# A change to a kernel

A Trainium2 kernel in Tile. Each change is traced through the code before it is run; then its result is given, and at the end why.

## The reference

~~~python
import jax, jax.numpy as jnp
from jax import lax
import numpy as np
D_MODEL = 1024
BATCH = 1
SEQ = 2048
DEPTH = 1
N_META = 16
ATT_HEAD_DIM = 128
ATT_HEADS = D_MODEL // ATT_HEAD_DIM
ATT_WIDTH = ATT_HEADS * ATT_HEAD_DIM
LRU_WIDTH = D_MODEL
LRU_BLOCK_DIM = 64
LRU_BLOCKS = LRU_WIDTH // LRU_BLOCK_DIM
MIX_WIDTH = ATT_WIDTH + LRU_WIDTH
IN_WIDTH = 4 * ATT_WIDTH + 2 * LRU_WIDTH
CONV_WIDTH = 4
LRU_C = 8.0
Q_BLOCK = 128
RMS_EPS = 1e-6
kernel_name = "hymba_stickbreak_rglru_hybrid"
def rmsnorm(x, g):
    xf = x.astype(jnp.float32)
    y = xf * lax.rsqrt(jnp.mean(xf * xf, axis=-1, keepdims=True) + RMS_EPS)
    return (y * g.astype(jnp.float32)).astype(x.dtype)
def stick_breaking_attention(q, k, v):
    B, T, _ = q.shape
    pad = Q_BLOCK - N_META
    Tp = T + pad
    nb = Tp // Q_BLOCK
    scale = 1.0 / np.sqrt(ATT_HEAD_DIM).astype(np.float32)
    def to_heads(t):
        t = jnp.pad(t.astype(jnp.float32), ((0, 0), (pad, 0), (0, 0)))
        return t.reshape(B, Tp, ATT_HEADS, ATT_HEAD_DIM).transpose(0, 2, 1, 3)
    qh, kh, vh = to_heads(q), to_heads(k), to_heads(v)
    q_blocks = qh.reshape(B, ATT_HEADS, nb, Q_BLOCK, ATT_HEAD_DIM).transpose(2, 0, 1, 3, 4)
    kpos = jnp.arange(Tp)
    def one_block(args):
        i, qi = args
        qpos = i * Q_BLOCK + jnp.arange(Q_BLOCK)
        mask = (kpos[None, :] < qpos[:, None]) & (kpos[None, :] >= pad)
        z = jnp.einsum('bhqd,bhkd->bhqk', qi, kh) * scale
        log_beta = jax.nn.log_sigmoid(z)
        log_1m = jnp.where(mask, log_beta - z, 0.0)
        suffix = lax.cumsum(log_1m, axis=3, reverse=True) - log_1m
        w = jnp.where(mask, jnp.exp(log_beta + suffix), 0.0)
        return jnp.einsum('bhqk,bhkd->bhqd', w, vh)
    o = lax.map(one_block, (jnp.arange(nb), q_blocks))
    o = o.transpose(1, 0, 3, 2, 4).reshape(B, Tp, ATT_WIDTH)[:, pad:]
    return o.astype(q.dtype)
def rglru_branch(x, conv_w, conv_b, gate_a_w, gate_a_b, gate_x_w, gate_x_b, lru_lambda):
    B, T, _ = x.shape
    xp = jnp.pad(x, ((0, 0), (CONV_WIDTH - 1, 0), (0, 0)))
    xc = conv_b + sum(xp[:, j:j + T] * conv_w[j] for j in range(CONV_WIDTH))
    xb = xc.reshape(B, T, LRU_BLOCKS, LRU_BLOCK_DIM)
    r = jax.nn.sigmoid(jnp.einsum('btni,nij->btnj', xb, gate_a_w).reshape(B, T, LRU_WIDTH) + gate_a_b)
    i = jax.nn.sigmoid(jnp.einsum('btni,nij->btnj', xb, gate_x_w).reshape(B, T, LRU_WIDTH) + gate_x_b)
    log_a = (LRU_C * r.astype(jnp.float32)) * jax.nn.log_sigmoid(lru_lambda.astype(jnp.float32))
    a = jnp.exp(log_a)
    b = jnp.sqrt(-jnp.expm1(2.0 * log_a)) * (i * xc).astype(jnp.float32)
    def combine(left, right):
        a1, b1 = left
        a2, b2 = right
        return a1 * a2, a2 * b1 + b2
    _, h = lax.associative_scan(combine, (a, b), axis=1)
    return h.astype(x.dtype)
def hybrid_layer(h, pre_g, post_g, w_in, w_out, att_out_g, lru_out_g, conv_w, conv_b,
                 gate_a_w, gate_a_b, gate_x_w, gate_x_b, lru_lambda):
    u = rmsnorm(h, pre_g)
    p = u @ w_in
    A = ATT_WIDTH
    q, k, v, g_att, x_lru, g_lru = jnp.split(p, [A, 2 * A, 3 * A, 4 * A, 4 * A + LRU_WIDTH], axis=-1)
    att = rmsnorm(stick_breaking_attention(q, k, v), att_out_g) * jax.nn.silu(g_att)
    lru = rglru_branch(x_lru, conv_w, conv_b, gate_a_w, gate_a_b, gate_x_w, gate_x_b, lru_lambda)
    lru = rmsnorm(lru, lru_out_g) * jax.nn.silu(g_lru)
    y = jnp.concatenate([att, lru], axis=-1) @ w_out
    return h + rmsnorm(y, post_g)
def setup_inputs(seed: int = 0) -> dict:
    key = jax.random.key(seed)
    ks = jax.random.split(key, 16)
    f32 = jnp.float32
    x = jax.random.normal(ks[0], (BATCH, SEQ, D_MODEL), f32)
    meta_tokens = jax.random.normal(ks[1], (N_META, D_MODEL), f32)
    pre_g = 1.0 + 0.02 * jax.random.normal(ks[2], (DEPTH, D_MODEL), f32)
    post_g = 1.0 + 0.02 * jax.random.normal(ks[3], (DEPTH, D_MODEL), f32)
    w_in = jax.random.normal(ks[4], (DEPTH, D_MODEL, IN_WIDTH), f32) * D_MODEL ** -0.5
    w_out = jax.random.normal(ks[5], (DEPTH, MIX_WIDTH, D_MODEL), f32) * MIX_WIDTH ** -0.5
    att_out_g = 1.0 + 0.02 * jax.random.normal(ks[6], (DEPTH, ATT_WIDTH), f32)
    lru_out_g = 1.0 + 0.02 * jax.random.normal(ks[7], (DEPTH, LRU_WIDTH), f32)
    conv_w = jax.random.normal(ks[8], (DEPTH, CONV_WIDTH, LRU_WIDTH), f32) * CONV_WIDTH ** -0.5
    conv_b = 0.1 * jax.random.normal(ks[9], (DEPTH, LRU_WIDTH), f32)
    gate_a_w = jax.random.normal(ks[10], (DEPTH, LRU_BLOCKS, LRU_BLOCK_DIM, LRU_BLOCK_DIM), f32) * LRU_BLOCK_DIM ** -0.5
    gate_a_b = 0.1 * jax.random.normal(ks[11], (DEPTH, LRU_WIDTH), f32)
    gate_x_w = jax.random.normal(ks[12], (DEPTH, LRU_BLOCKS, LRU_BLOCK_DIM, LRU_BLOCK_DIM), f32) * LRU_BLOCK_DIM ** -0.5
    gate_x_b = 0.1 * jax.random.normal(ks[13], (DEPTH, LRU_WIDTH), f32)
    a_c = jax.random.uniform(ks[14], (DEPTH, LRU_WIDTH), f32, 0.9, 0.999)
    a0 = a_c ** (1.0 / LRU_C)
    lru_lambda = jnp.log(a0) - jnp.log1p(-a0)
    return {"x": x, "meta_tokens": meta_tokens, "pre_g": pre_g, "post_g": post_g,
            "w_in": w_in, "w_out": w_out, "att_out_g": att_out_g, "lru_out_g": lru_out_g,
            "conv_w": conv_w, "conv_b": conv_b, "gate_a_w": gate_a_w, "gate_a_b": gate_a_b,
            "gate_x_w": gate_x_w, "gate_x_b": gate_x_b, "lru_lambda": lru_lambda}
def reference(x, meta_tokens, pre_g, post_g, w_in, w_out, att_out_g, lru_out_g, conv_w, conv_b,
              gate_a_w, gate_a_b, gate_x_w, gate_x_b, lru_lambda):
    B = x.shape[0]
    meta = jnp.broadcast_to(meta_tokens.astype(x.dtype)[None], (B, N_META, D_MODEL))
    h = jnp.concatenate([meta, x], axis=1)
    for l in range(DEPTH):
        h = hybrid_layer(h, pre_g[l], post_g[l], w_in[l], w_out[l], att_out_g[l], lru_out_g[l],
                         conv_w[l], conv_b[l], gate_a_w[l], gate_a_b[l], gate_x_w[l], gate_x_b[l],
                         lru_lambda[l])
    return h[:, N_META:]
_drawn_inputs = setup_inputs
def setup_inputs(seed=0):
    import zlib
    import numpy as np
    out = dict(_drawn_inputs(seed))
    spreads = {}
    factors = {'pre_g': 2.768,
     'post_g': 4.242,
     'att_out_g': 5.473,
     'lru_out_g': 5.939,
     'gate_a_b': 5.026,
     'gate_x_b': 3.06}
    for name, (base, spread) in spreads.items():
        noise = np.random.default_rng([zlib.crc32(name.encode()), seed]).standard_normal(out[name].shape)
        drawn = base * np.exp(spread * noise) if base else spread * noise
        out[name] = __import__('jax').numpy.asarray(drawn.astype(out[name].dtype))
    for name, factor in factors.items():
        out[name] = (out[name] * factor).astype(out[name].dtype)
    return out
~~~

## The kernel

This version passes the check below. Parts that the changes do not touch are left out, as marked.

~~~python
# ... lines 1 to 3 stand in the diff
from concourse import mybir
from concourse.masks import make_identity
F32 = mybir.dt.float32
F32R = mybir.dt.float32r
F16 = mybir.dt.float16
AF = mybir.ActivationFunctionType
ALU = mybir.AluOpType
AX = mybir.AxisListType
PSUM = bass.MemoryType.PSUM
DRAM = bass.MemoryType.DRAM
BF16 = mybir.dt.bfloat16
P = 128
D = 1024
KT = D // P
NM = 16
S = 2048
T = NM + S
H = 8
NQ = S // P
# ... lines 23 to 27 left out
VSC = 2.0 ** -21
WS = 16384.0
NB = 1 + 2 * NQ
CW, CB, GAB, GXB, LAM, LRG, ATG = 0, 32, 40, 48, 56, 64, 72
NPP = 80
# ... lines 33 to 41 left out
def segments(n):
    cols = NM + P * n
    m = -(-cols // 1024)
    base, extra = divmod(n, m)
    sizes = [base] * m
    for j in range(extra):
        sizes[m - 1 - j] += 1
    out, b = [], 0
    for j, s in enumerate(sizes):
        out.append((b, s, j == 0))
        b += s
    return out[::-1]
def hybrid_layer(nc, tc, I, out):
    import contextlib
    act, dve, pool, pe, sp = nc.scalar, nc.vector, nc.gpsimd, nc.tensor, nc.sync
# ... lines 57 to 59 left out
    dram = es.enter_context(tc.tile_pool(name="scratch", bufs=1, space=DRAM))
    al_d = [dram.tile([KT, P, 512], F32, name=f"al_d{g}") for g in range(4)]
    aa_d = [dram.tile([KT, P, 512], F32, name=f"aa_d{g}") for g in range(4)]
    yl_d = dram.tile([S, D], F32, name="yl_d")
    const = es.enter_context(tc.tile_pool(name="const", bufs=1))
    pp = const.tile([P, NPP], F32, name="pp")
# ... lines 66 to 70 left out
    nsp = const.tile([P, KT], F32, name="nsp")
    nsp_m = const.tile([P, KT], F32, name="nsp_m")
    nsp_m2 = const.tile([P, KT], F32, name="nsp_m2")
    rl = const.tile([P, NQ], F32, name="rl")
    ra = const.tile([P, NQ], F32, name="ra")
    acc_l = const.tile([P, S], F32, name="acc_l")
    acc_a = const.tile([P, S], F32, name="acc_a")
    prm = lambda base, j: pp[:, base + j:base + j + 1]
    kp = es.enter_context(tc.tile_pool(name="kqv", bufs=1))
    sg = es.enter_context(tc.tile_pool(name="seg", bufs=2))
    op = es.enter_context(tc.tile_pool(name="o", bufs=2))
    sm = es.enter_context(tc.tile_pool(name="small", bufs=4))
    psz = es.enter_context(tc.tile_pool(name="psz", bufs=2, space=PSUM))
    pso = es.enter_context(tc.tile_pool(name="pso", bufs=1, space=PSUM))
    p1 = contextlib.ExitStack()
    up = p1.enter_context(tc.tile_pool(name="u", bufs=1))
    wp = p1.enter_context(tc.tile_pool(name="w", bufs=2))
    st = p1.enter_context(tc.tile_pool(name="stage", bufs=4))
    p2 = contextlib.ExitStack()
    rp = p2.enter_context(tc.tile_pool(name="rows", bufs=4, side="right"))
    sl = p2.enter_context(tc.tile_pool(name="lstage", bufs=1, side="right"))
    psm = p1.enter_context(tc.tile_pool(name="psm", bufs=2, space=PSUM))
# ... lines 93 to 95 left out
    def frow():
        return sg.tile([P, 1040], F32, name="row", bufs=5)
    def row():
        return rp.tile([P, 1036], F32, name="lrow")
    def stage(tag):
        return (st if tag == "sa" else sl).tile([P, 512], F32, name=tag, bufs=2)
    def load_w(col, home=None, raw=None):
        if raw is None:
            raw = wp.tile([P, KT, P], F32, name="wraw", bufs=1)
        else:
            raw = raw[:, :D].rearrange("p (k c) -> p k c", k=KT)
        if home is None:
            wH = wp.tile([P, KT, P], F16, name="wH", bufs=3)
            wL = wp.tile([P, KT, P], F16, name="wL", bufs=3)
        else:
            wH, wL = (home.bitcast(F16)[:, x * D:(x + 1) * D].rearrange("p (k c) -> p k c", k=KT) for x in range(2))
        sp.dma_start(out=raw, in_=I["w_in"][col])
        m = sm.tile([P, 4], F32, name="wm", bufs=6)
# ... lines 114 to 119 stand in the diff
        dve.tensor_scalar(out=m[:, 1:2], in0=m[:, 1:2], scalar1=1e-30, scalar2=2.0 ** -W_EXP, op0=ALU.max, op1=ALU.mult)
        dve.tensor_scalar(out=m[:, 1:2].bitcast(I32), in0=m[:, 1:2].bitcast(I32), scalar1=0x7F800000, scalar2=None,
                          op0=ALU.bitwise_and)
        dve.reciprocal(out=m[:, 3:4], in_=m[:, 1:2])
# ... lines 124 to 131 stand in the diff
        for kt in range(KT):
            for a, b in ((wH, uH), (wH, uL), (wL, uH)):
# ... lines 134 to 140 stand in the diff
        return t
    def norm_tile(src, rows, t0):
        xt = frow()
        x2 = sg.tile([P, 1024], F32, name="w") if t0 // P % 2 else sg.tile([P, 1024], F32, name="wT", bufs=3)
        sp.dma_start(out=xt[:rows, :D], in_=src)
        ss = sm.tile([P, 1], F32, name="ss")
        act.activation(out=x2[:rows, :D], in_=xt[:rows, :D], func=AF.Square, accum_out=ss[:rows])
        act.activation(out=ss[:rows], in_=ss[:rows], func=AF.Sqrt, bias=eps[:rows], scale=1.0 / D)
        dve.reciprocal(out=ss[:rows], in_=ss[:rows])
        pool.tensor_tensor(out=xt[:rows, :D], in0=xt[:rows, :D], in1=pgt[:rows], op=ALU.mult)
        xh, xl = x2.bitcast(F16)[:, :D], x2.bitcast(F16)[:, D:2 * D]
# ... lines 152 to 154 left out
        if t0 < PE_T:
# ... lines 156 to 159 left out
            act.copy(out=uH[:, :, t0:t0 + rows], in_=z[:, 0, :, :rows])
            dve.tensor_copy(out=uL[:, :, t0:t0 + rows], in_=z[:, 1, :, :rows])
            return
        sp.dma_start_transpose(uH[:, :, t0:t0 + rows], xh[:rows])
        sp.dma_start_transpose(uL[:, :, t0:t0 + rows], xl[:rows])
    KV_CH = [(0, 144), (144, 384), (528, 512), (1040, 512), (1552, 512)]
    kqv = {}
# ... lines 167 to 187 stand in the diff
            kqv["vl"] = sm.tile([P, len(KV_CH)], F32, name="vl", bufs=2)
            kqv["vu"] = unscale(w, 1.0 / VSC)
        v = kqv["v"]
        c0, n = KV_CH[j]
        a = kp.tile([P, 1040], F32, name="va")
        if j == 0:
# ... lines 194 to 200 stand in the diff
        t = stage("sv").bitcast(F16).rearrange("p (x c) -> p x c", x=2)
        act.copy(out=t[:, 0, :n], in_=d)
        dve.tensor_tensor(out=t[:, 1, :n], in0=d, in1=t[:, 0, :n], op=ALU.subtract)
        o = 0
        if j == 0:
            tm = sm.tile([P, P], F16, name="tm", bufs=1)
            pool.memset(tm[:, 3 * NM:], 0.0)
            for x, y in enumerate((0, 0, 1)):
                dve.tensor_copy(out=tm[:, x * NM:(x + 1) * NM], in_=t[:, y, 0:NM])
            sp.dma_start_transpose(v[:, 0:1, :], tm)
            o = NM
        b0, nb = (c0 + o - NM) // P, (n - o) // P
        dve.tensor_scalar(out=kqv["vb"][:, b0:b0 + nb].unsqueeze(2),
                          in0=a[:, 1 + o:1 + n].rearrange("p (b c) -> p b c", c=P)[:, :, P - 1:P],
                          scalar1=kqv["vu"], scalar2=None, op0=ALU.mult)
        for x in range(2):
            sp.dma_start_transpose(v[:, 1 + x * NQ + b0:1 + x * NQ + b0 + nb, :], t[:, x, o:n])
    def z_scale(wq, wk):
# ... lines 219 to 274 stand in the diff
        dve.scalar_tensor_tensor(out=g[:, :n], in0=ps[:, :n], scalar=w, in1=g[:, :n], op0=ALU.mult, op1=ALU.mult)
        return g
    def att_out(h, g, o, vsc):
        cs = slice(g * 512, (g + 1) * 512)
        ot = op.tile([P, 512], F32, name="ot")
        for i in range(4):
            c = slice(i * P, (i + 1) * P)
            act.activation(out=ot[:, c], in_=o[:, c], func=AF.Identity, scale=vsc,
                           bias=kqv["vb"][:, 4 * g + i:4 * g + i + 1])
        sq = op.tile([P, 512], F32, name="sq", bufs=1)
        act.activation(out=sq, in_=ot, func=AF.Square)
        if h == 0:
            pool.tensor_scalar(out=acc_a[:, cs], in0=sq, scalar1=1.0, scalar2=0.0, op0=ALU.mult, op1=ALU.add)
        else:
            pool.tensor_tensor(out=acc_a[:, cs], in0=acc_a[:, cs], in1=sq, op=ALU.add)
# ... lines 290 to 301 stand in the diff
    X_CH = split_chunks(HT, 3)
    def decay():
        lam = pp[:, LAM:LAM + KT]
        y = sm.tile([P, KT], F32, name="y", bufs=1)
        s2 = sm.tile([P, KT], F32, name="s2", bufs=1)
        pol = sm.tile([P, KT], F32, name="pol", bufs=1)
        dve.scalar_tensor_tensor(out=y, in0=lam, scalar=-1.0, in1=lam, op0=ALU.mult, op1=ALU.min)
        act.activation(out=y, in_=y, func=AF.Exp)
        dve.tensor_scalar(out=s2, in0=y, scalar1=2.0, scalar2=None, op0=ALU.add)
# ... lines 311 to 320 left out
        dve.scalar_tensor_tensor(out=nsp, in0=pol, scalar=2.0, in1=y, op0=ALU.mult, op1=ALU.add)
        dve.tensor_scalar(out=nsp, in0=nsp, scalar1=8.0, scalar2=None, op0=ALU.mult)
        dve.tensor_scalar(out=nsp_m, in0=nsp, scalar1=-1.0, scalar2=None, op0=ALU.mult)
        dve.tensor_scalar(out=nsp_m2, in0=nsp, scalar1=-2.0, scalar2=None, op0=ALU.mult)
    def lru_gates_w(c):
        raw = sl.tile([P, 2, P], F32, name="graw", bufs=1)
        gH = sl.tile([P, 2, P], F32R, name="gH", bufs=1)
        gL = sl.tile([P, 2, P], F32R, name="gL", bufs=1)
        sp.dma_start(out=raw, in_=I["gates"][c])
# ... lines 330 to 336 stand in the diff
            if half == 0:
                pool.memset(xs[0][:, 0:3], 0.0)
# ... lines 339 to 400 stand in the diff
                n = min(512 - a, HT - o)
                dve.scalar_tensor_tensor(out=gt[:, a:a + n], in0=hs[half][:, o:o + n], scalar=prm(LRG, c),
                                         in1=gt[:, a:a + n], op0=ALU.mult, op1=ALU.mult)
                a += n
            sp.dma_start(out=al_d[g][c], in_=gt)
    def inv_rms(acc, i0, n, dst, home, pt):
        for g in range(i0, i0 + n, 4):
            b3 = home().bitcast(BF16)
            a = acc[:, g * P:g * P + 512]
            for x in range(3):
                part = b3[:, x * 512:(x + 1) * 512]
                act.copy(out=part, in_=a)
                if x < 2:
                    dve.tensor_tensor(out=a, in0=a, in1=part, op=ALU.subtract)
            for i in range(4):
                for x in range(3):
                    pe.matmul(out=pt[:, g + i:g + i + 1], lhsT=b3[:, x * 512 + i * P:x * 512 + (i + 1) * P], rhs=onesb[:, 0:1],
                              start=(x == 0), stop=(x == 2))
        s = slice(i0, i0 + n)
        act.activation(out=dst[:, s], in_=pt[:, s], func=AF.Sqrt, bias=eps, scale=1.0 / D)
        dve.reciprocal(out=dst[:, s], in_=dst[:, s])
    sp.dma_start(out=pp, in_=I["pp"])
# ... lines 423 to 427 left out
    sp.dma_start(out=pgt, in_=I["pre_g"])
    dve.tensor_reduce(out=gm[:, 0:1], in_=pgt, axis=AX.X, op=ALU.max, apply_absolute_value=True)
    dve.tensor_scalar(out=gm[:, 0:1], in0=gm[:, 0:1], scalar1=1e-15, scalar2=2.0 ** -U_EXP, op0=ALU.max, op1=ALU.mult)
    dve.tensor_scalar(out=ius.bitcast(I32), in0=gm[:, 0:1].bitcast(I32), scalar1=0x7F800000, scalar2=None,
                      op0=ALU.bitwise_and)
    dve.reciprocal(out=gm[:, 3:4], in_=ius)
    pool.tensor_scalar(out=pgt, in0=pgt, scalar1=gm[:, 3:4], scalar2=0.0, op0=ALU.mult, op1=ALU.add)
# ... lines 435 to 449 stand in the diff
    norm_tile(I["meta"], NM, 0)
    done, xdone, xs = 0, 0, []
    for j, (c0, n) in enumerate(KV_CH):
        while NM + P * done < c0 + n:
            norm_tile(I["x"][done * P:(done + 1) * P, :], P, NM + P * done)
            if done < 3:
                prefetch(row() if done == 2 else None, None if done == 2 else row())
            done += 1
        if j == 4:
            gw = lru_gates_w(0)
            hs = lru_mix(0, xs[:1], gw)
        if j == 0:
            wk = take("k0")
        elif j == 1:
            wv, wq, wx = take("v0"), take("q0"), take("xl0")
# ... lines 465 to 476 left out
    def load_wo(half, homes, c0=0, c1=KT):
        ws = []
        for c in range(c0, c1):
            raw = lw["ar"].tile([P, D], F32, name="araw")
            wH, wL = homes(c)
            sp.dma_start(out=raw, in_=I["w_out"][half * D + c * P:half * D + (c + 1) * P, :])
            act.copy(out=wH, in_=raw)
            dve.tensor_tensor(out=wL, in0=raw, in1=wH, op=ALU.subtract)
            ws.append((wH, wL))
        return ws
    lw = {}
    def load_early():
        lw["ar"] = es.enter_context(tc.tile_pool(name="ar", bufs=3, side="right"))
# ... lines 490 to 567 stand in the diff
    psy = es.enter_context(tc.tile_pool(name="psy", bufs=3, space=PSUM))
    def home_wo(c):
        pool = lw["wo"] if c < 2 else wo
        return tuple(pool.tile([P, D], F32R, name=f"wo{x}{c}") for x in "HL")
    def home_att(c):
        if c == 0:
            return tuple(kp.tile([P, D], F32R, name=n) for n in ("kH", "kL"))
        if c == 1:
            return tuple(kp.tile([P, D], F32R, name=n) for n in ("qH", "qL"))
# ... lines 577 to 582 left out
            return tuple(sg.tile([P, D], F32R, name="wT", bufs=3) for _ in range(2))
        return home_wo((8, 9, 0)[c - 5])
    def out_proj(src, tt, ws):
        raw = lw["ar"].tile([P, KT, P], F32, name="araw")
# ... lines 587 to 589 left out
        sp.dma_start(out=raw, in_=src[g][:, :, o * P:(o + 1) * P].rearrange("c p t -> p c t"))
        act.copy(out=aH, in_=raw)
        dve.tensor_tensor(out=aL, in0=raw, in1=aH, op=ALU.subtract)
        for half in range(2):
            ps = psy.tile([P, 512], F32, name="y")
            cs = slice(512 * half, 512 * half + 512)
            k = 0
            for c in range(KT):
                wH, wL = ws[c]
# ... lines 599 to 606 left out
        gt = op.tile([P, 512], F32, name="ot")
        for i in range(12 if g == 2 else 12, 4 * g + 4):
            attend(i, zs, o)
        ot = att_out(H - 1, g, o, vsc)
        att_gate(H - 1, g, None, None, ot, gt)
    for tt in range(NQ):
        for half, cs, ps in out_proj(al_d, tt, ws):
# ... lines 614 to 618 left out
    sp.dma_start(out=pg[:, :D], in_=I["post_g"])
    for tt in range(NQ):
        rs = slice(tt * P, (tt + 1) * P)
# ... lines 622 to 624 left out
        sp.dma_start(out=yl[:, :D], in_=yl_d[rs, :])
        sp.dma_start(out=xt[:, :D], in_=I["x"][rs, :])
        ss = sm.tile([P, 2], F32, name="ss")
        for half, cs, ps in out_proj(aa_d, tt, ws):
# ... lines 629 to 635 left out
        for half in range(2):
# ... lines 637 to 645 left out
    pp = np.concatenate([cw] + [col(f[n][0]) for n in ("conv_b", "gate_a_b", "gate_x_b", "lru_lambda",
                                                       "lru_out_g", "att_out_g")], axis=1)
    ga, gx = (f[n][0].reshape(KT, 2, 64, 64) for n in ("gate_a_w", "gate_x_w"))
    g = np.stack([np.concatenate([ga[:, 0], gx[:, 0]], axis=2), np.concatenate([gx[:, 1], ga[:, 1]], axis=2)], axis=2)
    gates = np.concatenate([g, g], axis=1)
# ... lines 651 to 675 left out
~~~

## The check

Each version is built for the chip and then run in the instruction-level simulator with its race detector on. The run must end, and the outputs must be finite and agree with the reference within bounds. A version can fail by a data race, a semaphore race, a deadlock, NaN or inf, wrong values, a read of memory that it has not written, or a refusal by the build. The simulator fills memory that was never written with NaN and refuses most reads of bytes that still belong to an earlier tile. Tile gives a tile its slot at its first write; tiles of one tag take their slots in the order in which the code first writes them, while other ready work may be reordered; a deadlock over slots is found when the kernel is built.

## Change 1, to the kernel above

~~~diff
--- before.py
+++ after.py
@@ -1,3 +1,4 @@
+import heapq
 import numpy as np
 import concourse.bass as bass
 import concourse.tile as tile
@@ -114,6 +115,7 @@
         dve.tensor_reduce(out=m[:, 0:1], in_=raw, axis=AX.XY, op=ALU.max, apply_absolute_value=True)
         dg = sm.tile([P, P], BF16, name="dg", bufs=1)
         dve.tensor_scalar(out=dg, in0=identb, scalar1=m[:, 0:1], scalar2=None, op0=ALU.mult)
+        yield
         ps = psm.tile([P, 512], F32, name="mm")
         pe.matmul(out=ps[:, :P], lhsT=onesb, rhs=dg, start=True, stop=True)
         dve.tensor_reduce(out=m[:, 1:2], in_=ps[:, :P], axis=AX.X, op=ALU.max)
@@ -124,8 +126,12 @@
         dve.tensor_scalar(out=m[:, 2:3], in0=m[:, 1:2], scalar1=ius, scalar2=None, op0=ALU.mult)
         act.activation(out=wH, in_=raw, func=AF.Copy, scale=m[:, 3:4])
         dve.scalar_tensor_tensor(out=wL, in0=raw, scalar=m[:, 3:4], in1=wH, op0=ALU.mult, op1=ALU.subtract)
-        return wH, wL, m[:, 2:3]
+        yield wH, wL, m[:, 2:3]
     def proj(w, c0, n):
+        for ps in proj_steps(w, c0, n):
+            pass
+        return ps
+    def proj_steps(w, c0, n):
         wH, wL, _ = w
         ps = psm.tile([P, 512], F32, name="mm")
         k = 0
@@ -134,7 +140,7 @@
                 pe.matmul(out=ps[:, :n], lhsT=a[:, kt, :], rhs=b[:, kt, c0:c0 + n],
                           start=(k == 0), stop=(k == 3 * KT - 1))
                 k += 1
-        return ps
+            yield ps
     def unscale(w, f):
         t = sm.tile([P, 1], F32, name="us", bufs=6)
         dve.tensor_scalar(out=t, in0=w[2], scalar1=f, scalar2=None, op0=ALU.mult)
@@ -167,21 +173,21 @@
     def pair(ps, n, hi, lo):
         act.activation(out=hi, in_=ps[:, :n], func=AF.Copy, scale=PSC)
         dve.scalar_tensor_tensor(out=lo, in0=ps[:, :n], scalar=PSC, in1=hi, op0=ALU.mult, op1=ALU.subtract)
-    def k_chunk(h, w, j):
+    def k_chunk(h, w, j, ps=None):
         if j == 0:
             kqv["kH"] = kp.tile([P, T], F16, name="kH")
             kqv["kL"] = kp.tile([P, T], F16, name="kL")
         c0, n = KV_CH[j]
-        pair(proj(w, c0, n), n, kqv["kH"][:, c0:c0 + n], kqv["kL"][:, c0:c0 + n])
-    def q_chunk(h, w, j):
+        pair(ps or proj(w, c0, n), n, kqv["kH"][:, c0:c0 + n], kqv["kL"][:, c0:c0 + n])
+    def q_chunk(h, w, j, ps=None):
         if j == 0:
             kqv["qH"] = kp.tile([P, S], F16, name="qH")
             kqv["qL"] = kp.tile([P, S], F16, name="qL")
         c0, n = KV_CH[j]
         if j == 0:
             c0, n = NM, n - NM
-        pair(proj(w, c0, n), n, kqv["qH"][:, c0 - NM:c0 - NM + n], kqv["qL"][:, c0 - NM:c0 - NM + n])
-    def v_chunk(h, w, j):
+        pair(ps or proj(w, c0, n), n, kqv["qH"][:, c0 - NM:c0 - NM + n], kqv["qL"][:, c0 - NM:c0 - NM + n])
+    def v_chunk(h, w, j, ps=None):
         if j == 0:
             kqv["v"] = kp.tile([P, NB, P], F16, name="v")
             kqv["vb"] = sm.tile([P, NQ], F32, name="vb", bufs=2)
@@ -194,7 +200,7 @@
             pool.memset(a[:, 0:1], 0.0)
         else:
             dve.tensor_copy(out=a[:, 0:1], in_=kqv["vl"][:, j - 1:j])
-        act.activation(out=a[:, 1:n + 1], in_=proj(w, c0, n)[:, :n], func=AF.Copy, scale=VSC)
+        act.activation(out=a[:, 1:n + 1], in_=(ps or proj(w, c0, n))[:, :n], func=AF.Copy, scale=VSC)
         dve.tensor_copy(out=kqv["vl"][:, j:j + 1], in_=a[:, n:n + 1])
         d = a[:, 520:520 + n]
         pool.tensor_tensor(out=d, in0=a[:, 0:n], in1=a[:, 1:n + 1], op=ALU.subtract)
@@ -219,56 +225,68 @@
         t = sm.tile([P, 1], F32, name="zs", bufs=2)
         dve.tensor_scalar(out=t, in0=wq[2], scalar1=wk[2], scalar2=-SCALE / PSC ** 2, op0=ALU.mult, op1=ALU.mult)
         return t
-    def attend(i, zs, o):
-        kH, kL, qH, qL, v = (kqv[n] for n in ("kH", "kL", "qH", "qL", "v"))
-        qs = slice(i * P, i * P + P)
-        ocol = slice((i % 4) * P, (i % 4) * P + P)
-        segs = segments(i + 1)
-        prev = None
-        for si, (b0, nb, meta) in enumerate(segs):
-            s0 = 0 if meta else NM + P * b0
-            m0 = NM if meta else 0
-            L = P * nb + m0
-            parts = 1 if L <= 512 else 2
-            n = L // parts
-            z = psz.tile([P, 2, 512], F32, name="z")
-            for a in range(parts):
-                c = slice(s0 + a * n, s0 + (a + 1) * n)
+    class Seg:
+        def __init__(self, i, si, b0, nb, meta, n):
+            self.i, self.si, self.b0, self.nb, self.meta, self.last = i, si, b0, nb, meta, si == n - 1
+            self.m0 = NM if meta else 0
+            self.s0 = 0 if meta else NM + P * b0
+            self.L = P * nb + self.m0
+        def scores(self):
+            kH, kL, qH, qL = (kqv[n] for n in ("kH", "kL", "qH", "qL"))
+            qs = slice(self.i * P, self.i * P + P)
+            self.parts = 1 if self.L <= 512 else 2
+            n = self.n = self.L // self.parts
+            self.z = z = psz.tile([P, 2, 512], F32, name="z")
+            for a in range(self.parts):
+                c = slice(self.s0 + a * n, self.s0 + (a + 1) * n)
                 for x, (l, r) in enumerate(((qH, kH), (qH, kL), (qL, kH))):
                     pe.matmul(out=z[:, a, :n], lhsT=l[:, qs], rhs=r[:, c], start=(x == 0), stop=(x == 2))
-            om = frow()
-            act.activation(out=om[:, :L].rearrange("p (a c) -> p a c", a=parts), in_=z[:, :parts, :n], func=AF.Sigmoid,
-                           scale=zs)
-            if si == 0:
+        def products(self, zs, prev):
+            L, nb, m0, om = self.L, self.nb, self.m0, frow()
+            act.activation(out=om[:, :L].rearrange("p (a c) -> p a c", a=self.parts), in_=self.z[:, :self.parts, :self.n],
+                           func=AF.Sigmoid, scale=zs)
+            if self.si == 0:
                 pool.affine_select(out=om[:, L - P:L], in_=om[:, L - P:L], pattern=[[-1, P]],
                                    compare_op=ALU.is_gt, fill=1.0, base=0, channel_multiplier=1)
             dve.tensor_tensor_scan(out=om[:, 0:L][:, ::-1], data0=om[:, 0:L][:, ::-1], data1=om[:, 0:L][:, ::-1],
-                                   initial=WS if si == 0 else prev, op0=ALU.mult, op1=ALU.bypass)
-            prev = om[:, 0:1]
-            nt = 2 * nb + (1 if meta else 0)
+                                   initial=WS if self.si == 0 else prev, op0=ALU.mult, op1=ALU.bypass)
+            nt = 2 * nb + (1 if self.meta else 0)
             w = sg.tile([P, 16 * P], F16, name="w", bufs=2)
-            r0 = P if meta else 0
+            r0 = P if self.meta else 0
             hi, lo = w[:, r0:r0 + nb * P], w[:, r0 + nb * P:r0 + 2 * nb * P]
-            if meta:
+            if self.meta:
                 pool.memset(w[:, 3 * NM:P], 0.0)
                 mv = w[:, 0:4 * NM].rearrange("p (x c) -> p x c", c=2 * NM)
                 act.copy(out=mv[:, :, 0:NM], in_=om[:, 0:NM].unsqueeze(1).broadcast_to([P, 2, NM]))
                 dve.tensor_tensor(out=w[:, NM:2 * NM], in0=om[:, 0:NM], in1=w[:, 0:NM], op=ALU.subtract)
             act.copy(out=hi, in_=om[:, m0:L])
             dve.tensor_tensor(out=lo, in0=om[:, m0:L], in1=hi, op=ALU.subtract)
-            wT = sg.tile([P, 16, P], F16, name="wT", bufs=3)
-            sp.dma_start_transpose(wT[:, :nt, :], w[:, :nt * P])
+            self.wT = sg.tile([P, 16, P], F16, name="wT", bufs=3)
+            sp.dma_start_transpose(self.wT[:, :nt, :], w[:, :nt * P])
+            self.t0 = nt - 2 * nb
+            return om[:, 0:1]
+        def output(self, o):
+            v, wT, nb, b0 = kqv["v"], self.wT, self.nb, self.b0
             prods = []
-            if meta:
+            if self.meta:
                 prods.append((v[:, 0, :], wT[:, 0, :]))
-            t0 = nt - 2 * nb
             for b in range(nb):
                 vH, vL = v[:, 1 + b0 + b, :], v[:, 1 + NQ + b0 + b, :]
-                tH, tL = wT[:, t0 + b, :], wT[:, t0 + nb + b, :]
+                tH, tL = wT[:, self.t0 + b, :], wT[:, self.t0 + nb + b, :]
                 prods += [(vH, tH), (vH, tL), (vL, tH)]
+            c = slice((self.i % 4) * P, (self.i % 4) * P + P)
             for x, (l, r) in enumerate(prods):
-                pe.matmul(out=o[:, ocol], lhsT=l, rhs=r, start=(si == 0 and x == 0),
-                          stop=(si == len(segs) - 1 and x == len(prods) - 1))
+                pe.matmul(out=o[:, c], lhsT=l, rhs=r, start=(self.si == 0 and x == 0),
+                          stop=(self.last and x == len(prods) - 1))
+    def tile_segs(i):
+        segs = segments(i + 1)
+        return [Seg(i, si, *t, len(segs)) for si, t in enumerate(segs)]
+    def attend(i, zs, o):
+        prev = None
+        for sg_ in tile_segs(i):
+            sg_.scores()
+            prev = sg_.products(zs, prev)
+            sg_.output(o)
     def silu(ps, n, w, tag):
         g = stage(tag)
         act.activation(out=g[:, :n], in_=ps[:, :n], func=AF.Sigmoid, scale=w)
@@ -290,12 +308,12 @@
         return ot
     def att_gate_early(h, g, w, us):
         sp.dma_start(out=aa_d[g][h], in_=silu(proj(w, NM + 512 * g, 512), 512, us, "sa"))
-    def att_gate(h, g, w, us, ot, gt=None):
+    def att_gate(h, g, w, us, ot, gt=None, ps=None):
         if w is None:
             gt = gt or stage("sa")
             sp.dma_start(out=gt, in_=aa_d[g][h])
         else:
-            gt = silu(proj(w, NM + 512 * g, 512), 512, us, "sa")
+            gt = silu(ps or proj(w, NM + 512 * g, 512), 512, us, "sa")
         dve.scalar_tensor_tensor(out=gt, in0=ot, scalar=prm(ATG, h), in1=gt, op0=ALU.mult, op1=ALU.mult)
         sp.dma_start(out=aa_d[g][h], in_=gt)
     HT = T // 2
@@ -330,7 +348,7 @@
         act.copy(out=gH, in_=raw)
         dve.tensor_tensor(out=gL, in0=raw, in1=gH, op=ALU.subtract)
         return gH, gL
-    def lru_x(c, m, w, us, xs):
+    def lru_x(c, m, w, us, xs, ps=None):
         half, j = divmod(m, 3)
         if j == 0:
             xs.append(row())
@@ -339,62 +357,80 @@
             else:
                 dve.tensor_copy(out=xs[1][:, 0:3], in_=xs[0][:, HT:HT + 3])
         a, n = X_CH[j]
-        ps = proj(w, half * HT + a, n)
+        ps = ps or proj(w, half * HT + a, n)
         act.activation(out=xs[half][:, 3 + a:3 + a + n], in_=ps[:, :n], func=AF.Copy, scale=us)
-    def lru_mix(c, xs, gw, left=None):
-        xcs, rs, ss = [], [], []
-        for xl in xs:
-            xc = row()
+    class Mix:
+        def __init__(self, c, xs, gw, left=None):
+            self.c, self.xs, self.gw, self.left, self.xcs, self.rs, self.cs = c, xs, gw, left, [], [], {}
+        def conv(self, m):
+            c, xl, xc = self.c, self.xs[m], row()
+            self.xcs.append(xc)
             dve.tensor_scalar(out=xc[:, :HT], in0=xl[:, 0:HT], scalar1=prm(CW, 4 * c), scalar2=prm(CB, c),
                               op0=ALU.mult, op1=ALU.add)
             for j in range(1, 4):
                 dve.scalar_tensor_tensor(out=xc[:, :HT], in0=xl[:, j:j + HT], scalar=prm(CW, 4 * c + j),
                                          in1=xc[:, :HT], op0=ALU.mult, op1=ALU.add)
-            R = frow()
-            for a, n in X_CH:
-                gH, gL = gw
-                for blk in range(2):
-                    own, oth = (slice(0, 64), slice(64, P))[::1 - 2 * blk]
-                    cs = sl.tile([P, X_CH[0][1]], F32R, name=f"cs{blk}", bufs=1)
-                    act.copy(out=cs[own, :n], in_=xc[own, a:a + n])
-                    dve.tensor_tensor(out=cs[oth, :n], in0=xc[own, a:a + n], in1=cs[own, :n], op=ALU.subtract)
-                    ps = psm.tile([P, 512], F32, name="gg", bufs=1)
-                    pe.matmul(out=ps[:, :n], lhsT=gH[:, blk, :], rhs=cs[:, :n], start=True, stop=False)
-                    pe.matmul(out=ps[:, :n], lhsT=gL[:, blk, :], rhs=cs[:, :n], start=False, stop=True)
-                    act.activation(out=R[own, a:a + n], in_=ps[own, :n], func=AF.Sigmoid, bias=pp[own, GAB + c:GAB + c + 1])
-                    act.activation(out=xl[own, a:a + n], in_=ps[oth, :n], func=AF.Sigmoid, bias=pp[oth, GXB + c:GXB + c + 1])
-            pool.tensor_tensor(out=xc[:, :HT], in0=xc[:, :HT], in1=xl[:, :HT], op=ALU.mult)
-            xcs.append(xc)
-            rs.append(R)
-        for R in rs:
-            s = frow()
-            act.activation(out=s[:, :HT], in_=R[:, :HT], func=AF.Tanh, scale=nsp[:, c:c + 1])
-            ss.append(s)
-        for xl, R, s in zip(xs, rs, ss):
-            act.activation(out=xl[:, :HT], in_=R[:, :HT], func=AF.Exp, scale=nsp_m[:, c:c + 1])
-            act.activation(out=R[:, :HT], in_=R[:, :HT], func=AF.Exp, scale=nsp_m2[:, c:c + 1])
-            dve.scalar_tensor_tensor(out=s[:, :HT], in0=R[:, :HT], scalar=1.0, in1=s[:, :HT], op0=ALU.add, op1=ALU.mult)
-        for s in ss:
-            act.activation(out=s[:, :HT], in_=s[:, :HT], func=AF.Sqrt)
-        for a_t, xc, s in zip(xs, xcs, ss):
-            half = 0 if left is None else 1
-            pool.tensor_tensor(out=xc[:, :HT], in0=xc[:, :HT], in1=s[:, :HT], op=ALU.mult)
-            init = left[:, HT - 1:HT] if half else 0.0
-            left = xc
-            dve.tensor_tensor_scan(out=xc[:, :HT], data0=a_t[:, :HT], data1=xc[:, :HT], initial=init,
-                                   op0=ALU.mult, op1=ALU.add)
-            act.activation(out=s[:, :HT], in_=xc[:, :HT], func=AF.Square)
-            lo = 0 if half else NM
-            dst = acc_l[:, half * HT + lo - NM:half * HT + HT - NM]
-            if c == 0:
-                pool.tensor_scalar(out=dst, in0=s[:, lo:HT], scalar1=1.0, scalar2=0.0, op0=ALU.mult, op1=ALU.add)
-            else:
-                pool.tensor_tensor(out=dst, in0=dst, in1=s[:, lo:HT], op=ALU.add)
-        return xcs
-    def lru_gate(c, w, us, hs):
-        for g in range(4):
+        def gate_in(self, m, k):
+            (a, n), blk = X_CH[k // 2], k % 2
+            own, oth = (slice(0, 64), slice(64, P))[::1 - 2 * blk]
+            xc = self.xcs[m]
+            self.cs[m, k] = cs = sl.tile([P, X_CH[0][1]], F32R, name=f"cs{blk}", bufs=1)
+            act.copy(out=cs[own, :n], in_=xc[own, a:a + n])
+            dve.tensor_tensor(out=cs[oth, :n], in0=xc[own, a:a + n], in1=cs[own, :n], op=ALU.subtract)
+        def gate_out(self, m, k):
+            (a, n), blk, c = X_CH[k // 2], k % 2, self.c
+            own, oth = (slice(0, 64), slice(64, P))[::1 - 2 * blk]
+            if k == 0:
+                self.rs.append(frow())
+            cs, R, xl = self.cs.pop((m, k)), self.rs[m], self.xs[m]
+            gH, gL = self.gw
+            ps = psm.tile([P, 512], F32, name="gg", bufs=1)
+            pe.matmul(out=ps[:, :n], lhsT=gH[:, blk, :], rhs=cs[:, :n], start=True, stop=False)
+            pe.matmul(out=ps[:, :n], lhsT=gL[:, blk, :], rhs=cs[:, :n], start=False, stop=True)
+            act.activation(out=R[own, a:a + n], in_=ps[own, :n], func=AF.Sigmoid, bias=pp[own, GAB + c:GAB + c + 1])
+            act.activation(out=xl[own, a:a + n], in_=ps[oth, :n], func=AF.Sigmoid, bias=pp[oth, GXB + c:GXB + c + 1])
+            if k == 5:
+                xc = self.xcs[m]
+                pool.tensor_tensor(out=xc[:, :HT], in0=xc[:, :HT], in1=xl[:, :HT], op=ALU.mult)
+        def ends(self):
+            c, ss, left = self.c, [], self.left
+            for R in self.rs:
+                s = frow()
+                act.activation(out=s[:, :HT], in_=R[:, :HT], func=AF.Tanh, scale=nsp[:, c:c + 1])
+                ss.append(s)
+            for xl, R, s in zip(self.xs, self.rs, ss):
+                act.activation(out=xl[:, :HT], in_=R[:, :HT], func=AF.Exp, scale=nsp_m[:, c:c + 1])
+                act.activation(out=R[:, :HT], in_=R[:, :HT], func=AF.Exp, scale=nsp_m2[:, c:c + 1])
+                dve.scalar_tensor_tensor(out=s[:, :HT], in0=R[:, :HT], scalar=1.0, in1=s[:, :HT], op0=ALU.add, op1=ALU.mult)
+            for s in ss:
+                act.activation(out=s[:, :HT], in_=s[:, :HT], func=AF.Sqrt)
+            for a_t, xc, s in zip(self.xs, self.xcs, ss):
+                half = 0 if left is None else 1
+                pool.tensor_tensor(out=xc[:, :HT], in0=xc[:, :HT], in1=s[:, :HT], op=ALU.mult)
+                init = left[:, HT - 1:HT] if half else 0.0
+                left = xc
+                dve.tensor_tensor_scan(out=xc[:, :HT], data0=a_t[:, :HT], data1=xc[:, :HT], initial=init,
+                                       op0=ALU.mult, op1=ALU.add)
+                act.activation(out=s[:, :HT], in_=xc[:, :HT], func=AF.Square)
+                lo = 0 if half else NM
+                dst = acc_l[:, half * HT + lo - NM:half * HT + HT - NM]
+                if c == 0:
+                    pool.tensor_scalar(out=dst, in0=s[:, lo:HT], scalar1=1.0, scalar2=0.0, op0=ALU.mult, op1=ALU.add)
+                else:
+                    pool.tensor_tensor(out=dst, in0=dst, in1=s[:, lo:HT], op=ALU.add)
+            return self.xcs
+    def lru_mix(c, xs, gw, left=None):
+        mix = Mix(c, xs, gw, left)
+        for m in range(len(xs)):
+            mix.conv(m)
+            for k in range(6):
+                mix.gate_in(m, k)
+                mix.gate_out(m, k)
+        return mix.ends()
+    def lru_gate(c, w, us, hs, gs=range(4), ps=None):
+        for g in gs:
             t0 = NM + 512 * g
-            gt = silu(proj(w, t0, 512), 512, us, "sl")
+            gt = silu(ps or proj(w, t0, 512), 512, us, "sl")
             a = 0
             while a < 512:
                 half, o = divmod(t0 + a, HT)
@@ -435,15 +471,31 @@
     ctile = {"q": 0, "k": 8, "v": 16, "ga": 24, "xl": 32, "gl": 40}
     order = ["k0", "v0", "q0", "xl0"]
     for h in range(H):
-        order += [f"gl{h}", f"ga{h}"][::1 if h else -1]
+        order += [f"{x}{h}" for x in ("gl", "ga")]
         if h + 1 < H:
-            order += [f"{x}{h + 1}" for x in ("xl", "k", "v", "q")]
+            order += [f"{x}{h + 1}" for x in ("xl", "k", "q", "v")]
+    order[4:7] = ["xl1", "ga0", "gl0"]
     loaded, cursor = {}, [0]
     def prefetch(home=None, raw=None):
         if cursor[0] < len(order):
             o = order[cursor[0]]
-            loaded[o] = load_w(ctile[o[:-1]] + int(o[-1]), home, raw)
             cursor[0] += 1
+            parts = load_w(ctile[o[:-1]] + int(o[-1]), home, raw)
+            next(parts)
+            loaded[o] = next(parts)
+    def prefetch_steps():
+        if cur.get("loading"):
+            clk.at(1.0, prefetch_steps)
+            return
+        cur["loading"] = True
+        o = order[cursor[0]]
+        cursor[0] += 1
+        parts = load_w(ctile[o[:-1]] + int(o[-1]))
+        next(parts)
+        def rest():
+            loaded[o] = next(parts)
+            cur["loading"] = False
+        clk.at(LAG_W, rest)
     def take(name):
         return loaded.pop(name)
     prefetch()
@@ -490,78 +542,220 @@
         lw["wo"] = es.enter_context(tc.tile_pool(name="woe", bufs=1, side="right"))
         return load_wo(1, lambda c: tuple(lw["wo"].tile([P, D], F32R, name=f"wo{x}{c}") for x in "HL"), 0, 2)
     NJ = len(KV_CH)
-    def lru_first(c):
-        w = take(f"xl{c}")
-        us = unscale(w, 1.0)
-        prefetch()
-        xs = []
-        for m in range(6):
-            lru_x(c, m, w, us, xs)
-        return xs
+    class Clock:
+        def __init__(self):
+            self.t, self.todo, self.n = 0.0, [], 0
+        def at(self, dt, f):
+            heapq.heappush(self.todo, (self.t + dt, self.n, f))
+            self.n += 1
+        def run(self):
+            while self.todo and self.todo[0][0] <= self.t:
+                heapq.heappop(self.todo)[2]()
+        def flush(self):
+            while self.todo:
+                t, _, f = heapq.heappop(self.todo)
+                self.t = max(self.t, t)
+                f()
+    clk = Clock()
+    LAG_W = 14.0
+    def task(w, c0, n, after):
+        for ps in proj_steps(w, c0, n):
+            clk.t += 3 * n / 2400
+            yield
+        after(ps)
+    def call(f):
+        f()
+        return
+        yield
+    def mix_steps(mix, m, lag, gap, then=None):
+        mix.conv(m)
+        mix.gate_in(m, 0)
+        mix.gate_in(m, 1)
+        def out(k):
+            mix.gate_out(m, k)
+            clk.t += 0.3
+            if k + 2 < 6:
+                mix.gate_in(m, k + 2)
+            if k < 5:
+                clk.at(gap, lambda: out(k + 1))
+            elif then:
+                clk.at(gap, then)
+        clk.at(lag, lambda: out(0))
+    def weave(h, zs, vsc, fill, fill_us):
+        segs = [x for i in range(NQ) for x in tile_segs(i)]
+        cost = [3.1 * x.L / 1000 + 1.2 for x in segs]
+        pe_us = sum((3 * x.L + 3 * P * x.nb) / 2400 for x in segs)
+        pace = (fill_us + pe_us) / sum(cost)
+        due, nz, no, prev, o = clk.t, 0, 0, None, None
+        ready = []
+        while no < len(segs):
+            clk.run()
+            if no < nz and segs[no].i < len(vready) and clk.t >= max(ready[no], vready[segs[no].i]):
+                x = segs[no]
+                if x.i % 4 == 0 and x.si == 0:
+                    o = pso.tile([P, 512], F32, name="o")
+                x.output(o)
+                clk.t += 3 * P * x.nb / 2400
+                no += 1
+                if x.i % 4 == 3 and x.last:
+                    ots[h, x.i // 4] = att_out(h, x.i // 4, o, vsc)
+                continue
+            if nz < len(segs) and clk.t >= due and nz - no < 4:
+                x = segs[nz]
+                x.scores()
+                prev = x.products(zs, prev if x.si else None)
+                clk.t += 3 * x.L / 2400
+                ready.append(clk.t + 8.0 + 0.0048 * x.L)
+                due = max(due, clk.t - 6.0) + pace * cost[nz]
+                nz += 1
+                continue
+            if fill and next(fill[0], 0) == 0:
+                fill.pop(0)
+            elif not fill:
+                t = [max(ready[no], vready[segs[no].i])] if no < nz else []
+                if nz < len(segs) and nz - no < 4:
+                    t.append(due)
+                if clk.todo:
+                    t.append(clk.todo[0][0])
+                clk.t = max(clk.t, min(t))
+    ots, nxt, vready = {}, {}, []
+    def head_tasks(h):
+        c = h + 1
+        wv, wg, wl = (lambda: cur["v"]), (lambda: cur["ga"]), (lambda: cur["gl"])
+        def start(x, name):
+            def f():
+                if x == "gl" and h:
+                    assert cur["hs of"] == h
+                cur[x] = take(name)
+                cur["u" + x] = unscale(cur[x], 1.0)
+            return call2(f)
+        def ga(g):
+            return late(lambda: task(cur["ga"], NM + 512 * g, 512,
+                                     lambda ps: gate_when(h, g, ps)))
+        def gl(g):
+            return late(lambda: task(cur["gl"], NM + 512 * g, 512,
+                                     lambda ps: lru_gate(h, None, cur["ugl"], cur["hs"], [g], ps)))
+        def xl(m):
+            half, j = divmod(m, 3)
+            a, n = X_CH[j]
+            return late(lambda: task(cur["xl"], half * HT + a, n,
+                                     lambda ps: lru_x(c, m, None, cur["uxl"], nxt["xs"], ps)))
+        def v(j):
+            def after(ps):
+                v_chunk(h, cur["v"], j, ps)
+                vready[:] += [clk.t + 9.0] * (KV_CH[j][1] // P)
+            return late(lambda: task(cur["v"], *KV_CH[j], after))
+        def conv(m):
+            def f():
+                if m == 0:
+                    nxt["mix"] = Mix(c, nxt["xs"], lru_gates_w(c))
+                    mix_steps(nxt["mix"], 0, 12.0, 4.0)
+            return call2(f)
+        f = []
+        vready.clear()
+        if h:
+            f += [v(j) for j in range(NJ)]
+            f += [call2(prefetch_steps)]
+            f += [start("gl", f"gl{h}"), start("ga", f"ga{h}")]
+            f += [gl(0), gl(1), ga(0), gl(2), gl(3), call2(prefetch_steps), ga(1)]
+            f += [start("xl", f"xl{c}"), xl(0), xl(1), xl(2), ga(2), ga(3), call2(prefetch_steps)]
+            f += [conv(0), xl(3), xl(4), xl(5), call2(prefetch_steps)]
+        else:
+            vready[:] = [0.0] * NQ
+            f += [start("xl", "xl1"), xl(0), xl(1), start("ga", "ga0"), ga(0), xl(2), xl(3), ga(1), xl(4), xl(5),
+                  call2(prefetch_steps), start("gl", "gl0"), gl(0), gl(1), ga(2), ga(3), call2(prefetch_steps),
+                  gl(2), gl(3), call2(prefetch_steps), conv(0)]
+        return f
+    def call2(f):
+        def g():
+            f()
+            return
+            yield
+        return g()
+    def late(f):
+        yield from f()
+    def gate_when(h, g, ps):
+        gt = silu(ps, 512, cur["uga"], "sa")
+        def f():
+            if (h, g) not in ots:
+                clk.at(1.0, f)
+                return
+            ot = ots.pop((h, g))
+            dve.scalar_tensor_tensor(out=gt, in0=ot, scalar=prm(ATG, h), in1=gt, op0=ALU.mult, op1=ALU.mult)
+            sp.dma_start(out=aa_d[g][h], in_=gt)
+        f()
+    def between(h):
+        cur["k"] = take(f"k{h}")
+        mix = nxt["mix"]
+        def end():
+            cur["hs"] = mix.ends()
+            cur["hs of"] = h
+        def second():
+            if len(mix.rs) == 1 and not mix.cs:
+                mix_steps(mix, 1, 6.0, 2.6, end)
+            else:
+                clk.at(1.0, second)
+        clk.at(0.0, second)
+        f = [late(lambda j=j: task(cur["k"], *KV_CH[j], lambda ps: k_chunk(h, cur["k"], j, ps))) for j in range(NJ)]
+        f += [call2(lambda: cur.__setitem__("q", take(f"q{h}"))), call2(prefetch_steps)]
+        f += [late(lambda j=j: task(cur["q"], *(KV_CH[j] if j else (NM, P)), lambda ps: q_chunk(h, cur["q"], j, ps))) for j in range(NJ)]
+        while f:
+            clk.run()
+            if next(f[0], 0) == 0:
+                f.pop(0)
+        prefetch_steps()
+        cur["v"] = take(f"v{h}")
     prefetch()
     prefetch()
-    for h in range(H):
-        if h:
-            hs = lru_mix(h, xs, lru_gates_w(h))
-        else:
-            hs += lru_mix(0, xs[1:], gw, hs[0])
-        if h:
-            wk = take(f"k{h}")
-            prefetch()
-            for j in range(NJ):
-                k_chunk(h, wk, j)
-            wv = take(f"v{h}")
-            prefetch()
-            for j in range(NJ):
-                v_chunk(h, wv, j)
-            wq = take(f"q{h}")
-            prefetch()
-            for j in range(NJ):
-                q_chunk(h, wq, j)
-        else:
-            wg = take("ga0")
-            prefetch()
-            for g in range(4):
-                att_gate_early(0, g, wg, unscale(wg, 1.0))
+    prefetch()
+    hs += lru_mix(0, xs[1:], gw, hs[0])
+    cur = {"v": wv, "k": wk, "q": wq, "hs": hs}
+    with tc.manual_schedule(engines={mybir.EngineType.PE}):
+        for h in range(H - 1):
+            if h:
+                between(h)
+            zs = z_scale(cur["q"], cur["k"])
+            vsc = unscale(cur["v"], 1.0 / (VSC * WS))
+            nxt["xs"] = []
+            fill = head_tasks(h)
+            weave(h, zs, vsc, fill, 82.0 if h else 61.5)
+            while fill:
+                clk.run()
+                if next(fill[0], 0) == 0:
+                    fill.pop(0)
+            if h == 0:
+                cur["v"] = None
+        between(H - 1)
+        clk.flush()
+    wv, wq, wk, hs = cur["v"], cur["q"], cur["k"], cur["hs"]
+    for h in (H - 1,):
+        for j in range(NJ):
+            v_chunk(h, wv, j)
         zs = z_scale(wq, wk)
         vsc = unscale(wv, 1.0 / (VSC * WS))
-        last = h == H - 1
+        last = True
         def gates():
             wl = take(f"gl{h}")
-            prefetch()
             lru_gate(h, wl, unscale(wl, 1.0), hs)
-            if h == 0:
-                return None, None
             wg = take(f"ga{h}")
-            usg = unscale(wg, 1.0)
-            prefetch()
-            return wg, usg
+            return wg, unscale(wg, 1.0)
         ots = []
-        for g in range(4):
+        for g in range(2):
             o = pso.tile([P, 512], F32, name="o")
             for i in range(4 * g, 4 * g + 4):
                 attend(i, zs, o)
             ots.append(att_out(h, g, o, vsc))
-            if g == 1:
-                wg, usg = gates()
-                if last:
-                    inv_rms(acc_l, 0, NQ, rl, row, psm.tile([P, 512], F32, name="mm"))
-                    break
-            if g:
-                att_gate(h, g - 1, wg, usg, ots[g - 1])
-        if last:
-            for g in range(2):
-                att_gate(h, g, wg, usg, ots[g])
-            p2.close()
-            early = load_early()
-            o = pso.tile([P, 512], F32, name="o")
-            for i in range(8, 12):
-                attend(i, zs, o)
-            for g in range(2, 4):
-                att_gate_early(h, g, wg, usg)
-        else:
-            att_gate(h, 3, wg, usg, ots[3])
-            xs = lru_first(h + 1)
+        wg, usg = gates()
+        inv_rms(acc_l, 0, NQ, rl, row, psm.tile([P, 512], F32, name="mm"))
+        for g in range(2):
+            att_gate(h, g, wg, usg, ots[g])
+        p2.close()
+        early = load_early()
+        o = pso.tile([P, 512], F32, name="o")
+        for i in range(8, 12):
+            attend(i, zs, o)
+        for g in range(2, 4):
+            att_gate_early(h, g, wg, usg)
     p1.close()
     wo = es.enter_context(tc.tile_pool(name="wo", bufs=1))
     at = es.enter_context(tc.tile_pool(name="a", bufs=2))
~~~

### Trace

1. The diff, hunk by hunk.
 - `import heapq`.
 - `load_w` becomes a generator split before its PSUM step. `proj` becomes `proj_steps`, yielding after each kt.
 - The chunk functions, `lru_x`, `att_gate` and `lru_gate` take an optional `ps`.
 - `attend` becomes class `Seg` (tags z, row, w, wT).
 - `lru_mix` becomes class `Mix` (tags lrow, row, cs0/cs1, gg).
 - `order` is permuted, and `prefetch_steps` is added.
 - The head loop becomes a clocked weave under `tc.manual_schedule(engines={mybir.EngineType.PE})`. Head 7 is written out separately.

2. Does any caller see a generator in place of a value? `prefetch` calls `next(parts)` twice and stores the second, the tuple. `proj` loops to the end and returns the last `ps`, the same tile each time. `next(fill[0], 0) == 0` is false for a yielded None and true at exhaustion. `ps or proj(...)` tests a tile's truth, as does `gt = gt or stage("sa")`, which the passing tail executes with a tile. Class methods close over `psz`, `sg` and `kqv` of the enclosing function. Names hold.

3. Prefetch order by hand: k0 v0 q0 xl0 | xl1 ga0 gl0 | k1 q1 v1 | gl1 ga1 | xl2 k2 q2 v2 | ... Four loads precede the three `prefetch()` calls, as far as the printed lines show (465-476 are hidden). That puts the cursor at 7. Head 0 adds 3 (10). Each `between` adds 2, and each of heads 1 to 6 adds 4. After head 6 the cursor is 10 + 36 = 46, and `between(7)` makes 48. The list is 4 + 16 + 28 = 48 long, so the unguarded `order[cursor[0]]` never overruns.

4. wH/wL have 3 slots; xl0 lives in a row. So load k reuses the slot of load k-3, not counting xl0. Since PE is now in program order, are all readers of the old weights emitted earlier?
 - k1 replaces xl1, issued after `xl(5)`.
 - q1 replaces ga0, after `ga(3)`; v1 replaces gl0, after `gl(3)`.
 - gl1 replaces k1, after the k tasks; ga1 replaces q1, after the q tasks.
 - xl2 replaces v1, after the five v tasks.
 - k2 replaces gl1, after `gl(3)`; q2 replaces ga1, after `ga(3)`; v2 replaces xl2, after `xl(5)`.
 
 Each holds, and the pattern repeats.

5. Is a weight taken before `rest` stores it, 14 units later? A full projection costs 8·3·2064/2400 = 20.6. ga1 is issued at the end of `between(1)` and taken after five v tasks, 20.6 later. xl2 is taken after five 512-column tasks, 25.6 later. q is taken after the k tasks. If a load is still pending, `clk.at(1.0, prefetch_steps)` retries and the cursor keeps the order. v2 may start a few units late, and 40 units follow before it is taken. Head 7's ga7 is finished by `clk.flush()`.

6. wm has 6 slots. gl0 is the seventh and needs one that an earlier tile has left; k0's is held until `z_scale` reads it, later in the code. That read is on VectorE and needs nothing from gl0, so it can go first. The old code likewise had a seventh load before `z_scale`. PE's max-matmul for gl0 can at most wait on it, without a cycle. Tag us (6) sees five new tiles a head: vsc, vu, ugl, uga, uxl. The tile replaced is always from the preceding head, and its readers are finished in the code.

7. PE order against z, row, w and wT. `nz - no < 4` means that when segment x is scored, outputs up to x-4 are emitted. z_x needs the sigmoid of x-2, which needs a row slot. om_x is freed after w_x is written and, where segment x+1 is of the same query tile, after the scan of x+1 has read it as `initial=`; w_x needs w_{x-2} transposed; wT_{x-2} needs output x-5. That output is earlier on PE. wT_x needs output x-3, which precedes output x. No cycle.

8. Row has 5 slots, and Mix holds R0, then R1, then s0 and s1. With two R there are three left for om. While s0 and s1 are alive, one om fits, yet a scan needs the previous om as `initial=`. Can that jam? The ends phase uses only ACT, VectorE and GpSimd on tiles already produced. It needs no later om, so it finishes and frees four slots. The wait is transient.

9. lrow has 4 slots. Head 1: hs takes two; xs0 and xc0 come after the last `gl` that reads hs; xs1 at `xl(3)`; xc1 in `between`. `xs[1][:, 0:3]` reads xs[0] columns 1032 to 1034, and the half-0 gates overwrite only 0 to 1031, so starting half 0 before `xl(3)` destroys nothing. `second` waits for `len(mix.rs) == 1 and not mix.cs`. After out(k) for k < 4, two cs remain and at k = 4 one does, so it is true only after k = 5. gH/gL for c are written after the preceding mix ended, which the assert enforces.

10. Can `assert cur["hs of"] == h` fail? Worst case, conv(0) is emitted at the end of head 0's weave: 12 + 5·4.3 is about 34, then 6 + 5·2.9 + 2.9 is about 23, so about 58. Before `start("gl")` come 41 in `between` and 20.6 of v tasks. Scores add more. The margin is thin but positive, and the fill should end before the last outputs, which adds slack.

11. Deferred gates. `gate_when` holds a "sa" tile (2 slots) until `ots` arrives, and ot has 2 slots with pso 1. A wrong order would block PE. Group costs are 9, 16.5, 26.5 and 34 of 86. Head 0 lasts about 105: att_out falls near 23, 43, 75 and 117, and ga0 to ga3 near 10, 36, 74 and 83. gt2 is requested after gates 0 and 1 are emitted. Head 1 lasts about 126: ga0 near 50 comes before att_out(2) near 88, and ga1 near 75 before att_out(3). The cycle is not reached.

12. V validity: chunks give 1 + 3 + 4·3 = 16 vready entries, and output of tile i needs entry i. So `kqv["v"]` already names the new head's tile, and the blocks read are written. `vb` is written by the same chunk.

13. PSUM: z 4, o 1, mm 2, gg 1 make 8 banks. Projections interleaved at kt steps accumulate in a bank of their own. The Trainium skill's page on PSUM says a first matmul clears its whole bank's bits. In o, tiles run one after another in disjoint columns, so no open group is cleared. A weight-max matmul inserted mid-projection takes the other mm slot, and the older mm is evacuated without PE.

14. Tail: head 7 redefines `ots`, but after the flush. `zs`, `vsc`, `o` and `hs` are all set. The order of attends and gates matches the former last-head branch. That PE keeps the written order is taken from what the name `manual_schedule` suggests.

15. Weighing: no certain fault was found. The riskiest access is the deferred gate holding "sa" and ot slots under a fixed PE order, closed by the fill order `gl(0), gl(1), ga(0)` and the pacing. The next risk is the assert's margin. The forecast is a pass; if it fails, a slot deadlock is the likeliest form.

Verdict before the run: it passes the check (chance of passing: 77 in 100).

### Result

The version passed the check.

## Why change 1 passed

A near version gave wrong values:

~~~text
output 0 (1, 2048, 1024): relative error 1.693e-01 (under 2e-2 is asked for); farthest at (0, 77, 633): -13.75154972076416 for 0.7240251898765564
~~~

From that version to this one:

~~~diff
--- before.py
+++ after.py
@@ -699,5 +699,5 @@
         f = [late(lambda j=j: task(cur["k"], *KV_CH[j], lambda ps: k_chunk(h, cur["k"], j, ps))) for j in range(NJ)]
         f += [call2(lambda: cur.__setitem__("q", take(f"q{h}"))), call2(prefetch_steps)]
-        f += [late(lambda j=j: task(cur["q"], *KV_CH[j], lambda ps: q_chunk(h, cur["q"], j, ps))) for j in range(NJ)]
+        f += [late(lambda j=j: task(cur["q"], *(KV_CH[j] if j else (NM, P)), lambda ps: q_chunk(h, cur["q"], j, ps))) for j in range(NJ)]
         while f:
             clk.run()
~~~

The easiest place to break is a range that now stands twice. `task` projects the columns it is given, while `q_chunk` separately decides what they mean: for `j == 0` it sets `c0, n = NM, n - NM`, that is 16 and 128, and `pair` reads `ps[:, :128]` into `qH`/`qL` columns 0 to 127. Before the change one call, `proj(w, c0, n)`, used the adjusted pair, so the two could not disagree. In this version `*(KV_CH[j] if j else (NM, P))` makes the task project positions 16 to 143, which is what `q_chunk` expects.

The near version passed `*KV_CH[j]`, which is `(0, 144)`. Column 0 of `ps` was then position 0, a meta token. `qH`/`qL` columns 0 to 127 received the queries of positions 0 to 127, 16 too early, in heads 1 to 7, which `between` builds. All bytes were written, so nothing but the values could show it. The reported farthest element is row 77, inside the only affected block, rows 0 to 127. The other query chunks and all key chunks use the same range on both sides.

The rule comes from the code: the columns in a handed-over `ps` must be those its consumer assumes.

On a chip. No chip run of this version is shown, and a pass in the simulator leaves that open.

The trace in hindsight. The forecast was right, but no step compared the column range given to `task` with the one in `q_chunk`, the fault of the near version. Step 2 looked only at the truth value of `ps`, and step 12 only at V.

Step 5 is false in "xl2 is taken after five 512-column tasks, 25.6 later": `ga(1)` also precedes `start("xl", ...)`, so six tasks, 30.7. Step 11's "near 10" for ga0 is too small if the unprinted `X_CH` pieces are 344 columns: xl(0), xl(1) and ga(0) alone take 12.0. Step 6 is false in "always from the preceding head": with six slots and five `us` tiles a head, head 2's `vsc` replaces a `us` tile of two heads before, whose readers are finished as well. None of these moves its step's conclusion.

Step 3 rested on left-out lines, and step 14 on what the name `manual_schedule` suggests. The pass settles the doubts over the assert's margin and the slots.

To carry over. When a projection is split from the function that consumes its result, compare the column range projected with the range the consumer assumes, above all for a first chunk that drops a prefix such as the 16 meta tokens.
